# A change to a kernel

A Trainium2 kernel in raw Bass. Each change is traced through the code before it is run; then its result is given, and at the end why.

## The inputs

From the reference program:

~~~python
D_MODEL = 1024
BATCH = 1
SEQ = 512
DEPTH = 2
DEC_BATCH = 8
DEC_SEQ = 1
PAST_LEN = 1024
PAGE_SIZE = 128
N_HEADS = 16
HEAD_DIM = 64
KV_HEADS_A = 4
KV_HEADS_B = 2
G_A = N_HEADS // KV_HEADS_A
G_B = N_HEADS // KV_HEADS_B
IDX_HEADS = 8
IDX_DIM = 64
TOPK_MAX = 256
WINDOW = 128
Q_BLOCK = 128
N_BUCKETS = 32
MAX_DISTANCE = 128
D_FF = 4 * D_MODEL
ALPHA = (2 * DEPTH) ** 0.25
BETA = (8 * DEPTH) ** -0.25
N_A_LAYERS = (DEPTH + 1) // 2
N_B_LAYERS = DEPTH // 2
LN_EPS = 1e-5
NEG = -1e30
ATTN_SCALE = HEAD_DIM ** -0.5
IDX_SCALE = IDX_HEADS ** -0.5 * IDX_DIM ** -0.5
A_SIZES = [N_HEADS * HEAD_DIM, KV_HEADS_A * HEAD_DIM, KV_HEADS_A * HEAD_DIM, IDX_HEADS * IDX_DIM, IDX_DIM, IDX_HEADS]
A_IN = sum(A_SIZES)
A_SPLIT_POINTS = [int(c) for c in np.cumsum(A_SIZES)[:-1]]
B_SIZES = [N_HEADS * HEAD_DIM, KV_HEADS_B * HEAD_DIM, KV_HEADS_B * HEAD_DIM]
B_IN = sum(B_SIZES)
B_SPLIT_POINTS = [int(c) for c in np.cumsum(B_SIZES)[:-1]]
~~~

The reference program's inputs, by name, type and shape:

~~~text
x_prompt: float32 [1, 512, 1024]
x_sample: float32 [8, 1, 1024]
cache_k: float32 [1, 80, 128, 4, 64]
cache_v: float32 [1, 80, 128, 4, 64]
cache_idx_k: float32 [1, 80, 128, 64]
state_win_k: float32 [1, 8, 128, 2, 64]
state_win_v: float32 [1, 8, 128, 2, 64]
page_table: int32 [8, 8]
rel_bias_table: float32 [32, 16]
a_w_in: float32 [1, 1024, 2120]
a_w_out: float32 [1, 1024, 1024]
a_idx_ln_g: float32 [1, 64]
a_idx_ln_b: float32 [1, 64]
b_w_in: float32 [1, 1024, 1280]
b_w_out: float32 [1, 1024, 1024]
b_sink: float32 [1, 16]
ln1_g: float32 [2, 1024]
ln1_b: float32 [2, 1024]
ln2_g: float32 [2, 1024]
ln2_b: float32 [2, 1024]
mlp_w1: float32 [2, 1024, 4096]
mlp_w2: float32 [2, 4096, 1024]
~~~

## The kernel

This version passes the check below. Parts that the changes do not touch are left out, as marked.

~~~python
from contextlib import ExitStack
import math
import numpy as np
import concourse.bass as bass
from concourse import mybir
F32 = mybir.dt.float32
F32R = mybir.dt.float32r
I32 = mybir.dt.int32
BF16 = mybir.dt.bfloat16
ALU = mybir.AluOpType
ACT = mybir.ActivationFunctionType
AXX = mybir.AxisListType.X
P = 128
D = 1024
KT = D // P
SEQ, DB = 512, 8
TOK = SEQ + DB
TG = TOK // 2
NH, HD = 16, 64
PAST, PAGE = 1024, 128
NPG = PAST // PAGE
POOL_PAGES = 80
IDXH = 8
TOPK_P, TOPK_S = 128, 256
NB_, MAXD = 32, 128
ALPHA = (2 * 2) ** 0.25
NEG = -1e30
TAKEN = -3.0e38
EPS = 1e-5
QSCALE = HD ** -0.5
ISCALE = IDXH ** -0.5 * HD ** -0.5
QT = SEQ // P
NATW = HD + IDXH + 256
# ... lines 34 to 37 left out
POOL_LO = (8, 16)
# ... lines 39 to 114 left out
def bucket(dist):
    n = np.maximum(np.asarray(dist), 0)
    exact = NB_ // 2
    nf = np.maximum(n, exact).astype(np.float32)
    large = exact + (np.log(nf / np.float32(exact)) / np.float32(math.log(MAXD / exact))
                     * np.float32(NB_ - exact)).astype(np.int32)
# ... lines 121 to 127 stand in the diff
    i, j = np.arange(P)[:, None], np.arange(P)[None, :]
    c[:, C_ID:C_ID + P] = np.eye(P)
    c[:, C_ONE:C_ONE + P] = 1.0 / D
    c[:, C_CAUS:C_CAUS + P] = np.where(j <= i, 0.0, NEG)
# ... lines 132 to 138 stand in the diff
                        one_hot(P - 1 - np.arange(P))], axis=1)
    return c, np.ascontiguousarray(h)
def digit_steps():
    h = np.tile(np.arange(NH, dtype=np.uint64), DB)
# ... lines 143 to 152 left out
def program(nc, io):
    with ExitStack() as ctx:
# ... lines 155 to 157 left out
        def place(name, shape, dt=F32, at=None):
            n = int(np.prod(shape[1:]))
            if at is None:
                at = words[0]
                words[0] += (n + 7) // 8 * 8
            off = (base + 31) // 32 * 32 + 4 * at
            assert off + 4 * n <= usable, (name, off + 4 * n, usable)
            return nc.alloc_sbuf_tensor_at(name, shape, dt, offset=off)
        def sem(name):
            return ctx.enter_context(nc.semaphore(name))
        UQ = place("UQ", [P, 14, TOK])
        YA = place("YA", [P, KT, TOK], at=6 * TOK)
        SEQS = place("SEQS", [16, 640], at=12 * TOK)
        X32 = place("X32", [P, KT, TOK])
        KVX = place("KVX", [P, 2, NPG, 256], at=14 * TOK)
        xw = words[0]
        XH = place("XH", [P, KT, TOK], F32R)
        XL = place("XL", [P, KT, TOK], F32R)
        KVR = [place(f"KVR{n}", [P, NPG, 256], at=xw + n * KT // 2 * TOK) for n in range(4)]
        BT = place("BT", [P, NH, 512], at=xw + 16640)
        KVB = place("KVB", [P, 4, NPG, 256], at=xw + 16640)
        hw = words[0]
# ... lines 180 to 186 stand in the diff
        PTB = place("PTB", [P, 2, 1024], at=hw + 3072)
        OV = place("OV", [112, 2, 256], at=hw + 4104 + 1032)
        KVI = place("KVI", [P, 2, NPG, 256], at=hw)
        BT0 = place("BT0", [P, NH, P], at=0)
        MK0 = place("MK0", [P, P], BF16, at=hw + 7472)
        DG = place("DG", [P, P], at=hw + 7344)
        PD = place("PD", [P, 1025], at=hw + 4096)
        KW = BT[:, 0:DB, 0:129]
        PBB = place("PBB", [P, 2, 1024], at=0)
        words[0] = xw + 16640 + NH * 512
        KVW = place("KVW", [P, 2, NPG, 256], at=words[0])
        WHI = place("WHI", [P, 2, KT, P], F32R)
        WLO = place("WLO", [P, 2, KT, P], F32R)
# ... lines 200 to 202 left out
        PTD = place("PTD", [P, NPG, P], at=rw)
        WRAW = place("WRAW", [P, 3, KT, P], at=words[0])
        words[0] += 2 * KT * P
        NAT = place("NAT", [P, 5, NATW])
# ... lines 207 to 213 left out
        WN = place("WN", [P, KT, NATW])
        SC = place("SC", [P, 3, 512], at=ww)
        MK12 = place("MK12", [P, 640], BF16, at=ww + 1536)
        MK3 = place("MK3", [P, 512], BF16, at=hw + 7600)
        RS = place("RS", [P, 2, 512], at=ww + 1536)
        VW = place("VW", [P, DB, P], at=ww)
        QBB = place("QBB", [P, DB * 144], at=ww + 1024)
# ... lines 221 to 227 left out
        SQS = place("SQS", [P, TOK], at=ww + 1544)
        SQA = place("SQA", [P, TOK], at=ww + 2064)
# ... lines 230 to 235 stand in the diff
        HHX = place("HHX", [P, 3, 4, TG], F32R, at=0)
        HLX = place("HLX", [P, 3, 4, TG], F32R, at=14 * TOK)
# ... lines 238 to 242 left out
        CST = place("CST", [P, C_END])
# ... lines 244 to 247 left out
        TREP = place("TREP", [NB_, P])
        LNP = place("LNP", [P, 4, 2, KT])
# ... lines 250 to 261 stand in the diff
        KST = place("KST", [P, 5, 6])
        KMV = place("KMV", [P, 5, 2])
# ... lines 264 to 273 left out
        slot_hi = (WHI[:, 0], WHI[:, 1], WQ[:, 0], WK[:, 0],
                   WBT[:, 0:KT, 0:P], WBT[:, 0:KT, P:2 * P])
# ... lines 276 to 282 left out
        PS = ctx.enter_context(nc.psum_tensor("PS", [P, 8, 512], F32))
        PSF = PS[:].rearrange("p a b -> p (a b)")
# ... lines 285 to 298 left out
        toe_out, toe_skew = sem("toe_out"), sem("toe_skew")
        toe_in = [sem(f"toe_in{t}") for t in range(QT)]
# ... lines 301 to 305 left out
        ev_act, ev_dve = sem("ev_act"), sem("ev_dve")
# ... lines 307 to 309 left out
        nat_mm, nat_ev = sem("nat_mm"), sem("nat_ev")
        kstat, ksd, kid = sem("kstat"), sem("ksd"), sem("kid")
# ... lines 312 to 317 stand in the diff
        r_ind, r_dig, ord_in = sem("r_ind"), sem("r_dig"), sem("ord_in")
        wd_ready, wb_ev = sem("wd_ready"), sem("wb_ev")
# ... lines 320 to 338 left out
        z_nat, z_qb, bwin = sem("z_nat"), sem("z_qb"), sem("bwin")
# ... lines 340 to 368 left out
        def load_page(eng, n, pg):
            fetch_page(eng, n, pg, page_number(eng, n, pg))
# ... lines 371 to 406 left out
        def _(sp):
# ... lines 408 to 428 left out
            sp.dma_start(bseq, SEQS[:]).then_inc(toe_out, 16)
# ... lines 430 to 442 left out
            sp.wait_ge(toe_out, 16)
            sp.dma_start(bass.AP(tensor=bskew.tensor, offset=0,
                                 ap=[[NH * SKEW + P // QUART, QUART], [SKEW, NH], [1, 640]]),
                         bass.AP(tensor=bseq.tensor, offset=0,
                                 ap=[[0, QUART], [640, NH], [1, 640]])).then_inc(toe_skew, 16)
            early(POOL_LO[0] // 2, 1)
            sp.wait_ge(toe_skew, 16)
            sp.wait_ge(is_relu, 3 * IDXH)
            sp.wait_ge(ds_mm, 3)
# ... lines 452 to 454 left out
            for u in range(POOL_LO[0] + 2, POOL_LO[1]):
                sp.wait_ge(lo_pool, LO_PIECES * (u - 1 - POOL_LO[0]))
# ... lines 457 to 469 left out
            sp.dma_start(io["vp"], NAT[:, 0:QT, HD + IDXH:NATW]).then_inc(outs, 16)
            sp.dma_start(io["vs"], NAT[0:DB, 4, HD + IDXH:NATW]).then_inc(outs, 16)
# ... lines 472 to 484 left out
            sp.dma_start(io["wkT"], UQ[:, 4, SEQ - P:SEQ]).then_inc(outs, 16)
            sp.dma_start(io["wv"], NAT[:, QT - 1, 0:P]).then_inc(outs, 16)
            later_units(B_IN // 2 + 4)
            for b in range(DB):
                sp.dma_start(VW[P - 1:P, b, :], NAT[b:b + 1, 4, 0:P]).then_inc(vwin_in, 16)
# ... lines 490 to 505 left out
        def _(pool):
            nc.gpsimd.memset(NAT[:, 4, :], 0.0).then_inc(z_nat, 1)
            nc.gpsimd.memset(QB[:], 0.0).then_inc(z_qb, 1)
            pool.wait_ge(pt_in, 16)
            for half in range(2):
                for c in range(4 - half * IDX_SP):
                    for pg in range(NPG):
                        load_index_page(pool, half, c, pg, idx_in)
            def low_part(u, slot):
                pool.wait_ge(hi_done, u + 1)
                for q in range(LO_PIECES):
                    k = slice(q * KT // LO_PIECES, (q + 1) * KT // LO_PIECES)
                    nc.gpsimd.tensor_tensor(WLO[:, slot, k], WRAW[:, slot, k],
                                            WHI[:, slot, k].bitcast(F32),
                                            ALU.subtract).then_inc(lo_pool, 1)
            for n in (6, 7):
# ... lines 522 to 535 stand in the diff
                low_part(u, u % 2)
            pool.wait_ge(bt_back, 16 * 4)
            for h in range(NH):
                nc.gpsimd.tensor_tensor(BT[:, h, 256:512], BT[:, h, 256:512],
                                        CST[:, C_WIN:C_WIN + 2 * P], ALU.add
                                        ).then_inc(bwin, 1)
        @block.tensor
        def _(pe):
            def unit(u, slot, hi, lo, waits=None, apart=False):
                w_hi, w_lo = (RNH, RNL) if apart else (WHI, WLO)
                for k in range(KT):
                    if waits and k in waits:
                        waits[k]()
                    for w, parts in ((w_hi, (hi, lo)), (w_lo, (hi,))):
                        tile = w[:, S1 + k // 4, k % 4, :] if apart else w[:, slot, k, :]
                        for x in parts:
                            for g in range(2):
                                mm = pe.matmul(PS[:, 2 * slot + g, 0:TG], tile,
# ... lines 554 to 556 left out
                    if u == A_OUT - 1 and k == KT // 2 - 1:
                        mm.then_inc(x_used, 1)
                mm.then_inc(unit_done, 1)
# ... lines 560 to 568 left out
            def wait_lo(u):
                if u < POOL_LO[0]:
                    pe.wait_ge(lo_dve, u + 1)
                elif u < POOL_LO[1]:
                    pe.wait_ge(lo_pool, LO_PIECES * (u + 1 - POOL_LO[0]))
                else:
                    pe.wait_ge(lo_dve, u + 1 - LO_SKIP)
            def part(bank, slot, k, g, hi, lo, done=None):
                for w, parts in ((slot_hi[slot], (hi, lo)), (slot_lo[slot], (hi,))):
                    for x in parts:
                        mm = pe.matmul(PS[:, bank, 0:TG], w[:, k, :],
# ... lines 580 to 582 left out
                if k == KT - 1 and done is not None:
                    mm.then_inc(done, 1)
            def first_mean(n, ev):
                pe.wait_ge(ev_dve, ev + 1)
                for g in range(2):
                    mm = pe.matmul(PS[:, 4 + g, 0:TG], ones, YA[:, 0, TG * g:TG * g + TG],
                                   start=True, stop=True)
                mm.then_inc(mp_mm, 1)
# ... lines 591 to 647 left out
            def mlp(n, base, ev_base):
# ... lines 649 to 669 left out
                def sevens(c):
# ... lines 671 to 705 left out
                    def product(p, block, ks):
# ... lines 707 to 711 left out
                        for k in ks:
                            hidden_block(p, block, k)
                            for w, x, first in ((RNH, hi, True), (RNH, lo, False),
                                                (RNL, hi, False)):
                                mm = pe.matmul(PS[:, bank, 0:TG], w[:, at, k, :], x[:, k, :],
                                               start=(first and k == 0), stop=(k == 3 and w is RNL))
                        if ks[-1] == 3:
                            mm.then_inc(unit_done if block in (A12, A22) else prod, 1)
# ... lines 720 to 746 left out
            def prompt_attention(tn, ktile, vtile, between=None, masked=False, ahead=None):
# ... lines 748 to 760 left out
                def logits(i):
# ... lines 762 to 774 left out
                    for e, g, at in tn.heads_at(i):
                        r = slice(HD * e, HD * e + HD)
                        at += tn.logits_at(i)
                        mm = pe.matmul(PSF[:, at:at + w],
# ... lines 779 to 781 left out
                    mm.then_inc(qk_mm, 1)
                def turn(i):
# ... lines 784 to 789 left out
                    for e, g, at in tn.heads_at(i):
                        for o in range(at, at + (hi - lo) * P, P):
                            mm = pe.transpose(PSF[:, 2048 + o:2048 + o + P],
                                              tn.pb[i % 3][:, o:o + P], ident)
                    mm.then_inc(pt_mm, 1)
                def output(i):
# ... lines 796 to 800 left out
                    for kb in range(hi - lo):
                        for e in range(2):
                            probs = tn.ptb[i % 2][:, 512 * e:512 * e + pairs * w].rearrange(
                                "p (g w) -> p g w", w=w)
                            mm = pe.matmul(PS[HD * e:HD * e + HD, 6 + i % 2, 0:pairs * P],
# ... lines 806 to 808 left out
                    mm.then_inc(o_mm, 1)
# ... lines 810 to 826 left out
            for k in range(KT):
                if k % 2 == 0:
                    pe.wait_ge(x_in[k // 2], 32)
                for t in range(5):
                    m = P if t < QT else DB
                    mm = pe.matmul(PS[0:m, t, 0:NATW], X32[:, k, t * P:t * P + m], WN[:, k, :],
                                   start=(k == 0), stop=(k == KT - 1))
                    if k == KT - 1:
                        mm.then_inc(nat_mm, 1)
# ... lines 836 to 841 left out
            items = [(t, h) for t in range(1, QT) for h in range(IDXH)]
            spans = ((0, 512), (512, 1024), (1024, 1025))
            def index_scores(n0, n1):
                for n in range(n0, n1):
                    t, h = items[n]
                    if n >= 4:
                        pe.wait_ge(is_relu, n - 3)
                    r = slice(HD * (h % 2), HD * (h % 2) + HD)
                    pe.matmul(PS[:, 4 + n % 4, 0:(t + 1) * P],
                              UQ[r, h // 2, t * P:(t + 1) * P], KIT[r, 0:(t + 1) * P],
                              start=True, stop=True).then_inc(is_mm, 1)
            def sample_scores():
                pe.wait_ge(is_relu, len(items))
                pe.wait_ge(qib_ready, 1)
# ... lines 856 to 864 stand in the diff
                    pe.wait_ge(ds_relu, n + 1)
                    mm = pe.matmul(PSF[:, 2048 + c0:2048 + c1], WB[:], SR[:, c0:c1],
                                   start=True, stop=True)
                mm.then_inc(ds_sum, 1)
            def digit(slot):
                if slot in SLOT_OF:
                    r = SLOT_OF.index(slot)
                    pe.wait_ge(r_ind, r + 1)
                    pe.matmul(PS[:, 7, r:r + 1], CST[:, C_BLK:C_BLK + P], IND[:],
                              start=True, stop=True).then_inc(r_dig, 1)
            for u in range(STATIC_UNITS):
                if u == 2:
                    pe.wait_ge(kid, 1)
                    for t in range(QT):
                        pe.transpose(PS[:, 4, t * P:(t + 1) * P],
                                     KID[:, t, :, :].rearrange("p a d -> p (a d)"), ident)
                    pe.transpose(PS[:, 5, 0:DB], KID[0:DB, 4, :, :].rearrange("p a d -> p (a d)"),
# ... lines 882 to 888 stand in the diff
                    pe.wait_ge(ev_act, 4)
                if u == 6:
                    sample_scores()
                wait_lo(u)
                if u >= 2:
# ... lines 894 to 901 stand in the diff
                    between = {0: lambda: digit(slot), 4: lambda: digit(slot + 1)}
                unit(u, u % 2, XH, XL, between)
            pe.wait_ge(ds_ev, 1)
            for c0, c1 in spans:
                pe.matmul(PSF[:, 2048 + c0:2048 + c1], TREP[:], ohd[:, c0:c1], start=True,
                          stop=False)
            pe.wait_ge(qb_ready, 1)
            for gp in range(2):
                if gp:
                    pe.wait_ge(qb_ready, 2)
                for quad in (range(0, 4), range(4, 8)):
# ... lines 913 to 915 left out
                    for c0 in (0, 512, 1024):
                        for n in quad:
# ... lines 918 to 920 left out
                            if c0 < 1024:
                                mm = pe.matmul(PSF[r, 2048 + c0:2048 + c0 + 512], q,
# ... lines 923 to 925 left out
                                if gp == 1 and c0 == 512:
                                    mm.then_inc(kv_used, 1)
                            else:
                                mm = pe.matmul(PSF[r, 3072:3073], q,
                                               UQ[:, 4 + gp, SEQ + b:SEQ + b + 1],
                                               start=False, stop=end)
            mm.then_inc(dl_mm, 1)
            def sample_out(b):
                return PS[32 * (b % 4):32 * (b % 4) + NH, 6 + b // 4, 0:256]
            def sample_values():
# ... lines 936 to 947 left out
                for quad in (range(0, 4), range(4, 8)):
                    for b in quad:
                        wait_kv(DB + b)
                    for k in range(NPG):
                        for b in quad:
                            mm = pe.matmul(sample_out(b), PTD[:, k, NH * b:NH * b + NH],
                                           kv_place(DB + b)[:, k, :], start=False,
                                           stop=(k == NPG - 1))
                            if k == NPG - 1:
                                mm.then_inc(kv_used, 1)
            pe.wait_ge(idr_ready, 1)
            def sample_a(i):
                if i == -1:
                    sample_values()
                if i == 0:
                    pe.wait_ge(ov_ev, 2)
                    for q in range(2):
                        for gp in range(2):
                            o = 256 * q + 128 * gp
                            mm = pe.transpose(PS[:, 7, o:o + 112], OV[:, q, gp * P:(gp + 1) * P],
                                              CST[0:112, 0:112])
                    mm.then_inc(do_mm, 1)
# ... lines 970 to 979 left out
            def turn_values():
                for t in range(QT):
                    pe.transpose(PS[:, 4, t * P:(t + 1) * P], UQ[:, 5, t * P:(t + 1) * P], ident)
                pe.transpose(PS[0:DB, 5, 0:P], UQ[:, 5, SEQ:TOK], ident).then_inc(vt_mm, 1)
            def input_tiles(j):
# ... lines 985 to 994 left out
                for k in range(k0, k0 + 4):
                    for w, parts in ((WHI, (XH, XL)), (WLO, (XH,))):
                        for x in parts:
                            for g in range(2):
                                mm = pe.matmul(PS[:, g, 0:TG], w[:, l % 2, k, :],
# ... lines 1000 to 1002 left out
                if k0:
                    mm.then_inc(unit_done, 1)
            def sample_b(i):
                if i == 10:
# ... lines 1007 to 1009 left out
                    for b in range(DB):
                        mm = pe.matmul(PS[:, 1, 0:P], QBB[:, b * P:(b + 1) * P],
                                       KW[:, b, 1:129], start=False, stop=(b == DB - 1))
                    mm.then_inc(dl_mm, 1)
# ... lines 1014 to 1016 left out
                if i == 13:
                    pe.wait_ge(dt_ev, 3)
                    pe.wait_ge(vwin_in, 16 * DB)
                    for b in range(DB):
                        mm = pe.matmul(PS[:, 1, P + b * NH:P + (b + 1) * NH], VW[:, b, :],
                                       PTDB[:, b * NH:(b + 1) * NH], start=True, stop=True)
                    mm.then_inc(do_mm, 1)
# ... lines 1024 to 1046 left out
        def _(act):
# ... lines 1048 to 1055 left out
            def mlp(n, base, ev_base, nxt):
# ... lines 1057 to 1060 left out
                def rectify(c, m, amid=None, after_high=None):
# ... lines 1062 to 1068 left out
                    nc.scalar.activation(RL[:].rearrange("p (g t) -> p g t", g=2),
                                         src, ACT.Relu).then_inc(relu_done, 1)
# ... lines 1071 to 1089 left out
                def start_sums(g, *ks):
# ... lines 1091 to 1093 left out
                    for k in ks:
                        nc.scalar.activation(YA[:, k:k + 2, c], X32[:, k:k + 2, c], ACT.Copy,
                                             scale=float(ALPHA)).then_inc(ya_init, 1)
# ... lines 1097 to 1127 left out
                def first_tiles():
                    pair = 4 * SEVEN * layer
                    def relu(m):
# ... lines 1131 to 1133 left out
                        nc.scalar.activation(RL[:].rearrange("p (g t) -> p g t", g=2),
                                             quad_banks(m), ACT.Relu).then_inc(relu_done, 1)
# ... lines 1136 to 1188 left out
            def last_units(n, b, ev, nxt):
# ... lines 1190 to 1217 left out
                def odd(g, q):
                    c = slice(TG * g, TG * g + TG)
                    act.wait_ge(scaled, 8 * n + 4 * g + q + 1)
                    for k in range(2 * q + even_on_dve(n, g, q), 2 * q + 2):
                        ins = nc.scalar.activation(X32[:, k, c], YA[:, k, c], ACT.Identity,
                                                   scale=LNP[:, n, 0, k:k + 1],
# ... lines 1224 to 1239 left out
                nc.scalar.activation(MP[:].rearrange("p (g t) -> p g t", g=2), PS[:, 4:6, 0:TG],
                                     ACT.Copy, scale=float(KT)).then_inc(mp_ev, 1)
# ... lines 1242 to 1366 left out
            for t in range(5):
                m = P if t < QT else DB
                act.wait_ge(nat_mm, t + 1)
                nc.scalar.activation(NAT[0:m, t, :], PS[0:m, t, 0:NATW], ACT.Copy
                                     ).then_inc(nat_ev, 1)
            act.wait_ge(seq_mm, 1)
            nc.scalar.activation(SEQS[:], PSF[0:16, 3072:3072 + 640], ACT.Copy
                                 ).then_inc(seq_ev, 1)
# ... lines 1375 to 1404 stand in the diff
                else:
                    nc.scalar.activation(UQ[:, u, :].rearrange("p (g t) -> p g t", g=2),
                                         banks(u % 2), ACT.Copy, scale=QSCALE
                                         ).then_inc(ev_act, 1)
                if u == 2:
                    act.wait_ge(kit_mm, 1)
                    nc.scalar.activation(KIT[:, 0:512], PS[:, 4, :], ACT.Copy
                                         ).then_inc(kit_ev, 1)
                    nc.scalar.activation(KIT[:, 512:520], PS[:, 5, 0:DB], ACT.Copy
# ... lines 1414 to 1421 stand in the diff
                    act.dma_start(io["kis"], KID[0:DB, 4, 0, :]).then_inc(outs, 16)
                if u == 8:
                    act.wait_ge(outs, 16 * 2)
                    act.wait_ge(ikn_ready, 1)
                    with act.Fori(0, 4) as pg:
                        load_page(act, 12, pg)
                if 6 <= u < 8:
                    with act.Fori(4 * (u % 2), 4 * (u % 2) + 4) as pg:
                        load_page(act, 2, pg)
            nc.scalar.activation(PNEW[0:1, 0:1], EPSC[0:1, :], ACT.Exp)
            load_values(act, 2, numbers)
            def load_bias(t):
                c0, c1 = 384 - P * t, 512 - P * t
# ... lines 1435 to 1474 left out
            for j in range(4):
                act.wait_ge(unit_done, B_IN + j + 1)
                nc.scalar.activation(UQ[:, 4 + j, :].rearrange("p (g t) -> p g t", g=2),
                                     quad_banks(j), ACT.Copy,
                                     scale=QSCALE if j >= 2 else 1.0).then_inc(ev_act, 1)
# ... lines 1480 to 1483 left out
            nc.scalar.activation(NAT[0:DB, 4, 0:P], PS[0:DB, 5, 0:P], ACT.Copy).then_inc(vt_ev, 1)
            def query_evict(j):
                if j % 2 and j < 12:
                    l = 4 + j // 2
                    act.wait_ge(unit_done, B_IN + l + 1)
                    nc.scalar.activation(UQ[:, 4 + l, :].rearrange("p (g t) -> p g t", g=2),
                                         banks(0), ACT.Copy, scale=QSCALE).then_inc(ev_act, 1)
# ... lines 1491 to 1514 left out
        def _(dve):
# ... lines 1516 to 1521 left out
            def low_part(u, slot):
                if isinstance(u, int):
                    dve.wait_ge(hi_done, u + 1)
                V.tensor_tensor(WLO[:, slot], WRAW[:, slot], WHI[:, slot].bitcast(F32),
                                ALU.subtract).then_inc(lo_dve, 1)
            def banks(slot):
                return PS[:, 2 * slot:2 * slot + 2, 0:TG]
            def mlp(n, base, ev_base, nxt):
# ... lines 1530 to 1617 left out
                def weight_sum(sv, p, block):
# ... lines 1619 to 1628 left out
                    elif block == S1:
                        dve.wait_ge(s_sum, 3 * q + 1)
                        V.tensor_tensor(SRAW[:].rearrange("p s k m -> p s (k m)"),
                                        WRAW[:, 1:3, 0:4].rearrange("p s k m -> p s (k m)"),
                                        a22.rearrange("p (o k) m -> p o (k m)", o=1).broadcast_to(
                                            [P, 2, 4 * P]), ALU.add).then_inc(s_sum, 1)
# ... lines 1635 to 1653 left out
                def take(sv, p, block):
# ... lines 1655 to 1658 left out
                    if block in (A12, A22):
                        to = YA[:, 2 * p + (block == A22), :].rearrange("p (g t) -> p g t", g=2)
                    else:
                        to = SUM1[:, p:p + 1, :] if block == A11 else SUM56[:, p]
# ... lines 1663 to 1729 left out
                for m in range(8):
# ... lines 1731 to 1738 left out
                    if m < len(steps):
                        if m:
                            dve.wait_ge(comb, 7 * layer + m)
                        to, more = steps[m]
                        V.tensor_tensor(to, to, more, ALU.add).then_inc(comb, 1)
# ... lines 1744 to 1746 left out
            def last_units(n, b, ev, residual, nxt):
# ... lines 1748 to 1764 left out
                def tile(k, pre):
# ... lines 1766 to 1768 left out
                    V.tensor_tensor(ya, ya, banks(k % 2), ALU.add).then_inc(ev_dve, 1)
# ... lines 1770 to 1778 left out
                def add_y(k, c):
                    dve.wait_ge(ys_done, sums[0])
                    V.tensor_tensor(YS[:, c], YS[:, c], YA[:, k, c], ALU.add).then_inc(ys_done, 1)
                    sums[0] += 1
                squares = [9 * n]
                def add_square(src, c, done):
# ... lines 1785 to 1787 left out
                    V.tensor_tensor(SQS[:, c], SQS[:, c], src, ALU.add).then_inc(sqs_done, 1)
# ... lines 1789 to 1837 left out
                if residual:
                    V.scalar_tensor_tensor(out=halves(YA[:, 0, :]), in0=halves(X32[:, 0, :]),
                                           scalar=float(ALPHA), in1=banks(0), op0=ALU.mult,
                                           op1=ALU.add).then_inc(ev_dve, 1)
# ... lines 1842 to 1855 left out
                V.tensor_tensor(YS[:], YA[:, 0, :], YA[:, 1, :], ALU.add).then_inc(ys_done, 1)
# ... lines 1857 to 1933 left out
            def prompt_attention(tn, sink, between=None, split=None):
                n0 = tn.n0
                def softmax_in(i):
# ... lines 1937 to 1945 left out
                    for j, (e, g, at) in enumerate(tn.heads_at(i)):
                        off = 384 - t * P + lo * P
                        h = b_heads(p + g)[e] if sink else a_heads(p + g)[e]
                        add = BT[:, h, off:off + w] if t or sink else BT0[:, h, :]
                        lg = tn.logits_at(i) + at
                        ins = V.tensor_tensor_reduce(out=tn.pb[i % 3][:, at:at + w],
                                                     in0=PSF[:, lg:lg + w], in1=add,
                                                     scale=1.0, scalar=TAKEN,
# ... lines 1954 to 1997 left out
                for i in range(tn.N + 1):
# ... lines 1999 to 2008 left out
                    if between:
                        between(i)
# ... lines 2011 to 2019 left out
            for u in range(2):
                low_part(u, u)
# ... lines 2022 to 2030 stand in the diff
            after(ins)
            for t in range(5):
# ... lines 2033 to 2038 left out
            def over_d(ap):
                return ap.rearrange("p (t o) -> p t o", o=1).broadcast_to([P, 5, HD])
            def over_t(ap):
                return ap.rearrange("p (o d) -> p o d", o=1).broadcast_to([P, 5, HD])
            after(V.tensor_tensor(z, NAT[:, :, 0:HD], over_d(KMV[:, :, 0]), ALU.subtract))
            after(V.tensor_tensor(z, z, over_d(KSD[:]), ALU.mult))
            after(V.tensor_tensor(z, z, over_t(IGB[:, 0, :]), ALU.mult))
            after(V.tensor_tensor(z, z, over_t(IGB[:, 1, :]), ALU.add))
            V.tensor_copy(KID[:, :, 1, :], z).then_inc(kid, 1)
            def sample_queries():
                dve.wait_ge(kit_ev, 2)
                dve.wait_ge(idx_in, 16 * NPG * (8 - IDX_SP))
                dve.wait_ge(idx_sp, 16 * NPG * IDX_SP)
                for half in range(2):
                    r = slice(HD * half, HD * half + HD)
                    ins = V.tensor_copy(
                        IK[r, :, 1024:1025],
                        KIT[r, SEQ:TOK].rearrange("p (c s) -> p c s", s=2)[:, :, half:half + 1])
# ... lines 2057 to 2063 stand in the diff
                            "p f (c s) -> p c s f", s=2)
                        ins = V.tensor_copy(qv[HD * half:HD * half + HD, :, 8 * half + par:
                                               8 * half + par + 8:2][:, :, 0:4], src[:, :, half, :])
                ins.then_inc(qib_ready, 1)
            items = [(t, h) for t in range(1, QT) for h in range(IDXH)]
            for u in range(2, 6):
# ... lines 2070 to 2080 stand in the diff
                if h == 0:
                    ins = V.tensor_scalar(SC[:, t - 1, 0:w], RS[:, n % 2, 0:w], wi, None, ALU.mult)
                else:
                    ins = V.scalar_tensor_tensor(out=SC[:, t - 1, 0:w], in0=RS[:, n % 2, 0:w],
                                                 scalar=wi, in1=SC[:, t - 1, 0:w],
# ... lines 2086 to 2092 stand in the diff
                after(V.scalar_tensor_tensor(out=d, in0=d, scalar=float(ISCALE), in1=caus,
                                             op0=ALU.mult, op1=ALU.add))
            V.tensor_copy(MK0[:], caus).then_inc(top_p, 1)
            left = [(t, i, half) for t in range(1, QT) for i in range(TOPK_P // 8)
                    for half in range(2)]
            def prompt_halves(count):
                for _ in range(min(count, len(left))):
# ... lines 2100 to 2105 stand in the diff
                    if i == TOPK_P // 8 - 1:
                        to_mask(sc, masks[t]).then_inc(top_p, 1)
            def prompt_rounds(count):
                prompt_halves(2 * count)
            def count_from(src, junk, r, threshold):
# ... lines 2111 to 2117 stand in the diff
                if r:
                    after(V.tensor_tensor(TB[:, 1:2], TB[:, 0:1], HSB[:, r:r + 1], ALU.bitwise_xor))
                count_from(DS[:], MSK[:], r, TF[:, 1:2] if r else HSF[:, 0:1])
                prompt_rounds(1)
# ... lines 2122 to 2141 left out
            for i in range(STEPS):
                r = DIGITS + i
                if i:
                    after(V.tensor_tensor(TF[:, 1:2], TF[:, 0:1], HSF[:, r:r + 1], ALU.add))
                count_from(MSK[:], DS[:], r, TF[:, 1:2] if i else HSF[:, r:r + 1])
                prompt_rounds(1 if i else 2)
                dve.wait_ge(r_dig, r + 1)
                if i:
                    after(V.scalar_tensor_tensor(out=TF[:, 0:1], in0=PS[:, 7, r:r + 1],
                                                 scalar=STEP[i], in1=TF[:, 0:1], op0=ALU.mult,
                                                 op1=ALU.add))
                else:
                    after(V.tensor_scalar(TF[:, 0:1], PS[:, 7, r:r + 1], STEP[0], None, ALU.mult))
# ... lines 2155 to 2161 stand in the diff
                for gp in range(2):
                    for e in range(2):
                        r = slice(HD * e, HD * e + HD)
                        k0, k1 = max(j0 - 4 * gp, 0), min(j1 - 4 * gp, 4)
                        if k0 < k1:
                            o = gp * 136 + 4 * e
                            src = UQ[r, 6 + 4 * gp + k0:6 + 4 * gp + k1, SEQ:TOK].rearrange(
                                "p j b -> p b j")
                            ins = V.tensor_copy(qv[r, :, o + k0:o + k1], src)
                return ins
            dve.wait_ge(ev_act, 10)
            queries(0, 4).then_inc(qb_ready, 1)
            dve.wait_ge(ev_act, A_OUT - 1)
# ... lines 2175 to 2181 stand in the diff
                    after(V.tensor_tensor_reduce(out=PD[:], in0=logits, in1=MSK[:], scale=1.0,
                                                 scalar=TAKEN, op0=ALU.add, op1=ALU.max,
# ... lines 2184 to 2189 left out
            def sample_normalise(n, probs, sink):
                dve.wait_ge(d_exp, n)
                if sink:
                    after(V.tensor_tensor(DST[:, 2:3], DST[:, 2:3], DST[:, 3:4], ALU.add))
# ... lines 2194 to 2223 left out
            dve.wait_ge(bwin, NH)
# ... lines 2225 to 2228 left out
            def sample_b(i):
                if i == 2:
                    V.memset(QBB[:], 0.0).then_inc(z_qb, 1)
# ... lines 2232 to 2235 left out
                if i == 9:
                    dve.wait_ge(ev_act, A_OUT + 10)
                    dve.wait_ge(z_qb, 3)
# ... lines 2239 to 2340 left out
~~~

## The check

Each version is built for the chip and then run in the instruction-level simulator with its race detector on. The run must end, and the outputs must be finite and agree with the reference within bounds. A version can fail by a data race, a semaphore race, a deadlock, NaN or inf, wrong values, a read of memory that it has not written, or a refusal by the build. The simulator fills memory that was never written with NaN and refuses most reads of bytes that still belong to an earlier tile.

## Change 1, to the kernel above

~~~diff
--- before.py
+++ after.py
@@ -121,7 +121,7 @@
     return np.where(n < exact, n, np.minimum(large, NB_ - 1))
 def one_hot(dist):
     return (np.arange(NB_)[:, None] == bucket(dist)[None, :]).astype(np.float32)
-C_ID, C_ONE, C_CAUS, C_WIN, C_WD, C_BLK, C_SAM, C_END = 0, 128, 256, 384, 640, 704, 832, 840
+C_ID, C_ONE, C_CAUS, C_WIN, C_WD, C_BLK, C_SAM, C_END = 0, 128, 256, 384, 640, 768, 896, 904
 H_SEQ, H_DEC, H_WIN, H_END = 0, 640, 640 + 1025, 640 + 1025 + 128
 def constants():
     c = np.zeros((P, C_END), np.float32)
@@ -132,7 +132,8 @@
     dist = i + P - np.arange(2 * P)[None, :]
     c[:, C_WIN:C_WIN + 2 * P] = np.where((dist >= 0) & (dist < P), 0.0, NEG)
     for b in range(DB):
-        c[b, C_WD + 8 * b:C_WD + 8 * b + 8] = 1.0
+        at = C_WD + 32 * (b // 2) + 8 * (b % 2)
+        c[b, at:at + IDXH] = 1.0
         c[NH * b:NH * b + NH, C_SAM + b] = 1.0
         c[NH * b + 1:NH * b + NH, C_BLK + NH * b:C_BLK + NH * b + NH] = 1.0
     h = np.concatenate([one_hot(511 - np.arange(640)), one_hot(PAST - np.arange(PAST + 1)),
@@ -180,7 +181,7 @@
         HH = place("HH", [P, KT, TOK], F32R)
         HL = place("HL", [P, KT, TOK], F32R)
         IK = place("IK", [P, 4, 1025], at=hw)
-        SR = place("SR", [HD, 1025], at=hw + 4104)
+        SR = place("SR", [P, 1025], at=hw + 4104)
         ORD = place("ORD", [P, 1025], at=hw + 4104)
         QB = place("QB", [P, 2176], at=hw + 4104 + 1032)
         PB = place("PB", [P, 3, 1024], at=hw)
@@ -230,6 +231,7 @@
         SQB = place("SQB", [P, TOK], at=rw + TOK)
         WQ = place("WQ", [P, 2, KT, P], F32R, at=0)
         WK = place("WK", [P, 2, KT, P], F32R, at=kw)
+        RS3 = place("RS3", [P, IDXH - 1, 4 * P], at=7 * TOK)
         WBT = place("WBT", [P, NH, 512], F32R, at=xw + 16640)
         RNH = place("RNH", [P, 8, 4, P], F32R, at=xw + 16640)
         RNL = place("RNL", [P, 8, 4, P], F32R, at=xw + 16640 + 8 * 512)
@@ -250,12 +252,12 @@
         IGB = place("IGB", [P, 2, HD])
         SNK = place("SNK", [P, NH])
         SND = place("SND", [P, 1])
-        WB = place("WB", [HD, P])
+        WB = place("WB", [P, P])
         HSF = place("HSF", [P, 16])
         TF = place("TF", [P, 4])
         CNT = place("CNT", [P, 1])
         IND = place("IND", [P, 1])
-        WD = place("WD", [DB, HD])
+        WD = place("WD", [DB, P])
         PT = place("PT", [1, 64], I32)
         EPSC = place("EPSC", [P, 1])
         TBL = place("TBL", [P, 1])
@@ -312,6 +314,7 @@
         kit_mm, kit_ev = sem("kit_mm"), sem("kit_ev")
         seq_mm, seq_ev = sem("seq_mm"), sem("seq_ev")
         is_mm, is_relu, is_acc = sem("is_mm"), sem("is_relu"), sem("is_acc")
+        is_scaled, is_pool = sem("is_scaled"), sem("is_pool")
         qib_ready, ikn_ready = sem("qib_ready"), sem("ikn_ready")
         ds_mm, ds_relu, ds_sum = sem("ds_mm"), sem("ds_relu"), sem("ds_sum")
         ds_ev = sem("ds_ev")
@@ -522,14 +525,23 @@
                 for pg in range(NPG):
                     load_page(pool, n, pg)
             numbers = page_numbers(pool, 1, V_HALF + V_LATE)
-            pool.wait_ge(ds_mm, 3)
-            nc.gpsimd.memset(QB[:], 0.0).then_inc(z_qb, 1)
-            for pg in range(4):
-                load_page(pool, 3, pg)
+            def add_heads(h0, h1):
+                for h in range(h0, h1):
+                    pool.wait_ge(is_scaled, h + 1)
+                    if h > 1:
+                        pool.wait_ge(is_pool, h - 1)
+                    nc.gpsimd.tensor_tensor(SC[:, 2, :], SC[:, 2, :], RS3[:, h - 1, :], ALU.add
+                                            ).then_inc(is_pool, 1)
+            add_heads(1, 4)
             for u in range(POOL_LO[0], A_OUT):
                 low_part(u, u % 2)
-                if u < POOL_LO[0] + 4:
-                    load_page(pool, 3, 4 + u - POOL_LO[0])
+                if u == POOL_LO[0]:
+                    add_heads(4, IDXH)
+                    nc.gpsimd.memset(QB[:], 0.0).then_inc(z_qb, 1)
+                else:
+                    for pg in range(2 * (u - POOL_LO[0] - 1), 2 * (u - POOL_LO[0])):
+                        if pg < NPG:
+                            load_page(pool, 3, pg)
             load_first_values(pool, 1, numbers)
             load_values(pool, 1, numbers)
             for u in range(A_OUT, POOL_LO[1]):
@@ -856,9 +868,9 @@
                 pe.wait_ge(ikn_ready, 1)
                 for c0, c1 in spans:
                     for c in range(4):
-                        mm = pe.matmul(PSF[0:HD, 2048 + c0:2048 + c1],
-                                       QB[:, HD * c:HD * c + HD], IK[:, c, c0:c1],
-                                       start=(c == 0), stop=(c == 3))
+                        r = slice(32 * c, 32 * c + 32)
+                        mm = pe.matmul(PSF[r, 2048 + c0:2048 + c1], QB[:, r], IK[:, c, c0:c1],
+                                       start=True, stop=True)
                     mm.then_inc(ds_mm, 1)
             def sample_sums():
                 for n, (c0, c1) in enumerate(spans):
@@ -882,7 +894,7 @@
                                  CST[0:DB, 0:DB])
                     pe.wait_ge(wd_ready, 1)
                     pe.wait_ge(seq_ev, 1)
-                    pe.transpose(PS[0:HD, 6, 0:DB], WD[:], CST[0:DB, 0:DB]).then_inc(kit_mm, 1)
+                    pe.transpose(PS[:, 6, 0:DB], WD[:], CST[0:DB, 0:DB]).then_inc(kit_mm, 1)
                 if u == 5:
                     pe.wait_ge(kit_ev, 2)
                     pe.wait_ge(wb_ev, 1)
@@ -894,8 +906,8 @@
                     pe.wait_ge(ev_act, u - 1)
                 slot = 2 * (u - 6)
                 if u == 5:
-                    between = {k: (lambda k=k: index_scores(3 * k, 3 * k + 3))
-                               for k in range(KT)}
+                    between = {k: (lambda k=k: index_scores(4 * k, 4 * k + 4))
+                               for k in range(len(items) // 4)}
                 elif u == 6:
                     between = {2: sample_sums}
                 else:
@@ -1375,30 +1387,42 @@
             act.wait_ge(kstat, 1)
             nc.scalar.activation(KSD[:], KMV[:, :, 1], ACT.Sqrt, bias=EPSC[:]).then_inc(ksd, 1)
             items = [(t, h) for t in range(1, QT) for h in range(IDXH)]
+            def weigh_last_tile():
+                act.wait_ge(is_relu, 3 * IDXH)
+                for h in range(IDXH):
+                    x = RS3[:, h - 1, :] if h else SC[:, 2, :]
+                    nc.scalar.activation(x, x, ACT.Copy, scale=NAT[:, 3, HD + h:HD + h + 1]
+                                         ).then_inc(is_scaled, 1)
             for u in range(STATIC_UNITS):
                 if u == 5:
                     for n, (t, h) in enumerate(items):
                         act.wait_ge(is_mm, n + 1)
-                        if n >= 2:
+                        if 2 <= n < 2 * IDXH:
                             act.wait_ge(is_acc, n - 1)
-                        nc.scalar.activation(RS[:, n % 2, 0:(t + 1) * P],
-                                             PS[:, 4 + n % 4, 0:(t + 1) * P], ACT.Relu
+                        if n == 2 * IDXH:
+                            act.wait_ge(toe_out, 16)
+                        to = (RS[:, n % 2, 0:(t + 1) * P] if t < 3 else
+                              RS3[:, h - 1, :] if h else SC[:, 2, :])
+                        nc.scalar.activation(to, PS[:, 4 + n % 4, 0:(t + 1) * P], ACT.Relu
                                              ).then_inc(is_relu, 1)
                 if u == 6:
                     numbers = page_numbers(act, 2, V_HALF + V_LATE)
                     for n, (c0, c1) in enumerate(((0, 512), (512, 1024), (1024, 1025))):
                         act.wait_ge(ds_mm, n + 1)
-                        nc.scalar.activation(SR[:, c0:c1], PSF[0:HD, 2048 + c0:2048 + c1],
+                        nc.scalar.activation(SR[:, c0:c1], PSF[:, 2048 + c0:2048 + c1],
                                              ACT.Relu).then_inc(ds_relu, 1)
                     act.wait_ge(ds_sum, 1)
                     nc.scalar.activation(DS[:], PSF[:, 2048:2048 + 1025], ACT.Copy,
                                          scale=float(ISCALE)).then_inc(ds_ev, 1)
                     act.dma_start(ORD[:], io["ord"]).then_inc(ord_in, 16)
+                    weigh_last_tile()
                 if u == A_OUT - 1:
                     load_first_values(act, 2, numbers)
                 act.wait_ge(unit_done, u + 1)
                 if u + 2 < A_OUT:
                     high_part(u + 2, u % 2)
+                if u >= 7:
+                    act.wait_ge(is_pool, min(u - 6, IDXH - 1))
                 if u < 6:
                     nc.scalar.activation(UQ[:, u, :].rearrange("p (g t) -> p g t", g=2),
                                          banks(u % 2), ACT.Copy).then_inc(ev_act, 1)
@@ -1414,8 +1438,8 @@
                                          ).then_inc(kit_ev, 1)
                     nc.scalar.activation(
                         WB[:].rearrange("p (b h) -> p b h", b=DB),
-                        PS[0:HD, 6, 0:DB].rearrange("p (b o) -> p b o", o=1).broadcast_to(
-                            [HD, DB, NH]), ACT.Copy).then_inc(wb_ev, 1)
+                        PS[:, 6, 0:DB].rearrange("p (b o) -> p b o", o=1).broadcast_to(
+                            [P, DB, NH]), ACT.Copy).then_inc(wb_ev, 1)
                 if u == 3:
                     act.wait_ge(kid, 1)
                     act.dma_start(io["kip"], KID[:, 0:QT, 0, :]).then_inc(outs, 16)
@@ -2022,9 +2046,9 @@
             dve.wait_ge(nat_ev, 5)
             dve.wait_ge(cst_in, 16 * 10)
             V.tensor_copy(IDR[:], ident).then_inc(idr_ready, 1)
-            V.tensor_tensor(WD[:].rearrange("p (b h) -> p b h", b=DB),
-                            NAT[0:DB, 4:5, HD:HD + IDXH].broadcast_to([DB, DB, IDXH]),
-                            CST[0:DB, C_WD:C_WD + HD].rearrange("p (b h) -> p b h", b=DB),
+            V.tensor_tensor(WD[:].rearrange("p (b h) -> p b h", h=IDXH),
+                            NAT[0:DB, 4:5, HD:HD + IDXH].broadcast_to([DB, P // IDXH, IDXH]),
+                            CST[0:DB, C_WD:C_WD + P].rearrange("p (b h) -> p b h", h=IDXH),
                             ALU.mult).then_inc(wd_ready, 1)
             for t in range(5):
                 ins = V.bn_stats(KST[:, t, :], NAT[:, t, 0:HD])
@@ -2057,7 +2081,7 @@
                 ins.then_inc(ikn_ready, 1)
                 dve.wait_ge(z_qb, 1)
                 dve.wait_ge(ev_act, 4)
-                qv = QB[:, 0:320].rearrange("p (c x) -> p c x", x=80)
+                qv = QB[:, 0:P].rearrange("p (c x) -> p c x", x=32)
                 for half in range(2):
                     for par in range(2):
                         src = UQ[HD * par:HD * par + HD, 0:4, SEQ:TOK].rearrange(
@@ -2070,11 +2094,7 @@
                 low_part(u, u % 2)
             def to_mask(sc, mask):
                 return V.tensor_scalar(mask, sc, -2.0e38, NEG, ALU.is_gt, ALU.mult)
-            for n, (t, h) in enumerate(items):
-                if n == 8:
-                    low_part(6, 0)
-                if n == 16:
-                    sample_queries()
+            for n, (t, h) in enumerate(items[:2 * IDXH]):
                 dve.wait_ge(is_relu, n + 1)
                 w = (t + 1) * P
                 wi = NAT[:, t, HD + h:HD + h + 1]
@@ -2086,7 +2106,11 @@
                                                  op0=ALU.mult, op1=ALU.add)
                 ins.then_inc(is_acc, 1)
                 dve.wait_ge(is_acc, n + 1)
-            for t in range(1, QT):
+            sample_queries()
+            low_part(6, 0)
+            def finish_scores(t):
+                if t == 3:
+                    dve.wait_ge(is_pool, IDXH - 1)
                 V.tensor_scalar(SC[:, t - 1, 0:t * P], SC[:, t - 1, 0:t * P], float(ISCALE), None,
                                 ALU.mult)
                 d = SC[:, t - 1, t * P:(t + 1) * P]
@@ -2100,6 +2124,8 @@
                     t, i, half = left.pop(0)
                     sc = SC[:, t - 1, 0:(t + 1) * P]
                     if half == 0:
+                        if i == 0:
+                            finish_scores(t)
                         after(V.max(MX8[:], sc))
                         continue
                     after(V.match_replace(sc, MX8[:], sc, TAKEN))
@@ -2111,7 +2137,7 @@
                 after(V.tensor_scalar(junk, src, threshold, None, ALU.is_ge, ALU.add,
                                       accum_out=CNT[:]))
                 V.tensor_scalar(IND[:], CNT[:], TOPK_S - 0.5, None, ALU.is_ge).then_inc(r_ind, 1)
-            prompt_rounds(10)
+            prompt_rounds(5)
             low_part(7, 1)
             dve.wait_ge(ds_ev, 1)
             for r in range(DIGITS):
@@ -2155,7 +2181,7 @@
             V.tensor_scalar(MSK[:], MSK[:], TF[:, 0:1], NEG, ALU.is_lt, ALU.mult
                             ).then_inc(mask_done, 1)
             dve.wait_ge(mask_done, 1)
-            prompt_rounds(5)
+            prompt_rounds(7)
             dve.wait_ge(z_qb, 2)
             qv = QB[:].rearrange("p (b x) -> p b x", x=272)
             def queries(j0, j1):
@@ -2175,7 +2201,7 @@
             queries(4, 7)
             dve.wait_ge(ev_act, A_OUT)
             queries(7, 8).then_inc(qb_ready, 1)
-            prompt_rounds(5)
+            prompt_rounds(8)
             def sample_max(n, logits, sink):
                 dve.wait_ge(dl_mm, n)
                 if n == 1:
~~~

### Trace

1. Hunks in order.
- `C_BLK`, `C_SAM`, `C_END` move up by 64; `CST` grows 256 B.
- `constants`: WD mask columns become `C_WD + 32*(b//2) + 8*(b%2)`.
- `SR` goes from 64 to 128 partitions.
- `RS3` is new: [P, 7, 512] at word `7 * TOK`, over `UQ`.
- `WB` goes to 128 partitions; `WD` to [8, 128].
- Semaphores `is_scaled`, `is_pool` are new.
- Pool: `add_heads` is new; the QB memset, the pages of 3 and the `ds_mm` wait move or go.
- PE: sample scores in four 32-partition outputs; wider WD transpose; four index scores per k.
- ACT: last-tile relu into `RS3` and `SC[:, 2]`, `weigh_last_tile`, `is_pool` wait before evictions; wider SR and WB.
- DVE: WD product, `qv` pitch 32, 16 items instead of 24, `finish_scores` moved, rounds 5/7/8.

2. Constants and WD. `C_WD` 640 plus 128 gives 768 = `C_BLK`; plus 128 gives 896; plus 8 gives 904. For b=7, at = 640+96+8 = 744, ending at 752, inside the block. The WD product has shapes [8,16,8] in all three operands. Growth is 256 B each for `CST` and `WD`, small; the total cannot be formed.

3. Do the query columns match the WD rows? `qv` is `QB[:, 0:P]` with x=32, written at `8*half + par + 2j` for block c, that is sequence b = 2c+half and head 2j+par. WD has sequence b at 32*(b//2)+8*(b%2). They agree. Columns 16 to 31 of each block are zero from the first QB memset, so rows 16 to 31 of each quadrant come out 0, and their WB weight is 0 too. No unwritten row reaches the WB matmul: SR is written in all 128 partitions from PSUM rows that the four matmuls write.

4. The four matmuls write `PSF[32c:32c+32]` with `start=True, stop=True`. Does one clear another's bits? The Trainium skill's PSUM page puts the zero region at bank × quadrants written, so each c has its own. Output starts of 0/32/64/96 are legal column tiles. The reader waits on `ds_mm`, attached to the last of the four, and matmuls complete in program order. The wide transpose `PS[:, 6, 0:DB]` still follows `seq_ev`, and `wb_ev` is awaited at u == 5. This closes.

5. The removed `pool.wait_ge(ds_mm, 3)`: can the second QB memset hit PE's read of QB? The memset now follows `add_heads(4, IDXH)`, whose last wait is `is_scaled >= 8`. ACT increments it in `weigh_last_tile`, after `act.wait_ge(ds_sum, 1)`, and PE's `ds_sum` follows all `ds_mm` matmuls. Ordered. `z_qb` still counts to 2 before `queries`.

6. Index score counts. 24 items in groups of four fill k = 0..5. First: n=0 needs nothing. n=4 waits `is_relu >= 1`; n=23 waits 20. ACT's `is_acc` wait for n=2..15 is 1..14, and DVE increments 16 times. At n=16 ACT waits `toe_out >= 16`, which covers the DMA read of `SEQS` (words 6240 to 6880, inside RS3). DVE's `RS` reads end with item 15; `MK12` over RS is written later by DVE itself. Fine.

7. Is there a cycle? Pool blocks in `add_heads(1, 4)` until `is_scaled >= 4`, hence on `ds_sum`. That needs unit 6 to begin: `wait_lo(6)` wants `lo_dve >= 7`, from DVE's `low_part(6, 0)`, which follows `sample_queries`. Its inputs (`idx_in`, first `z_qb`, `ev_act >= 4`) are earlier. Pool's `low_part(8)` wants `hi_done >= 9`, given by ACT at u=6 after `unit_done >= 7`, before any `is_pool` wait. ACT at u=10 wants `is_pool >= 4`, which follows that. DVE's `is_pool >= 7` in `finish_scores(3)` needs nothing later. No cycle. Rounds: 5+7+8 = 20, as 10+5+5.

8. SC[:, 2] passes from ACT (relu, then weigh, after `is_relu >= 24`) to Pool (h=1 waits `is_scaled >= 2`) and through Pool with `is_pool >= h-1`, then to DVE at `is_pool >= 7`. All operands are SBUF, legal for GpSimd. Ordered.

9. RS3 against UQ. RS3 starts at word 7*520 = 3640 with pitch `4 * P` = 512; UQ's pitch is `TOK` = 520.
- RS3 row 0: 3640 to 4152. Row 1: 4152 to 4664. Row 2: 4664 to 5176.
- UQ slot 7: 3640 to 4160. Slot 8: 4160 to 4680.
So UQ slot 7 covers row 0 and the first 8 words of row 1. Slot 8 reaches 16 words into row 2. In general slot 7+m needs rows 0..m+1 released, that is `is_pool >= m+2`.

10. The wait is `act.wait_ge(is_pool, min(u - 6, IDXH - 1))`. At u=7 it is 1, which means h=1 has finished reading row 0. Then the `else` branch writes `UQ[:, u, :]`, two groups of 260, all 520 columns, including words 4152 to 4160. Row 1 is read by Pool's h=2: `nc.gpsimd.tensor_tensor(SC[:, 2, :], SC[:, 2, :], RS3[:, h - 1, :], ALU.add)`, whose completion is `is_pool == 2`.

11. Does anything else put Pool's h=2 before the eviction of unit 7? ACT also waits `unit_done >= 8`. PE's unit 7 goes through `wait_lo(7)`: 7 < `POOL_LO[0]`, so `lo_dve >= 8`, from DVE's `low_part(7, 1)` after `prompt_rounds(5)`. Those ten halves are all t=1 (32 halves per tile), so `finish_scores(3)` with its `is_pool` wait has not come. PE's `digit(2)` and `digit(3)` wait on `r_ind`, from early DVE digits, with 32 rounds needed before t=3. `ev_act >= 6` is ACT's own. ACT's `high_part` for u=9 rests on lines left out; SP's printed `lo_pool` wait starts with u=10. No printed line links unit 7 to Pool's second add.

12. Later slots. u=8 waits 2 but needs 3: unit 8 needs `lo_pool` pieces issued by Pool after h=3, so Pool's queue gives at least issue order there; the GPSIMD page says that consecutive Pool instructions are no barrier between cores, though each core serves its own partitions in turn. u=9 needs h=4; `lo_pool` for unit 9 comes after all seven adds. u=13 waits 7, the full count. The unprotected place is therefore u=7.

13. In practice Pool's second add probably ends well before 48 matmuls of unit 7, so values may come out right; but that is timing, not order. The race detector looks for ordering, and the 8 words of row 1, read by Pool and written by ACT, have none. The other changes (quadrant scores, QB reuse, SC handover, counts) close. Forecast: a data race on words 4152 to 4160, between the eviction into `UQ[:, 7, 512:520]` and the read of `RS3[:, 1, 0:8]`.

Verdict before the run: it fails with a data race (chance of passing: 17 in 100).

### Result

The version failed with a data race.

~~~text
RaceCondition: Single-core race (core 0)
WRITE(UQ_49) without proper synchronization with prior op READ(RS3_109) which is Pool instruction #73, but this WRITE is only synchronized with Pool instructions through #72.
Prior Instruction I-2347 :  PL TensorTensor wait:S[is_pool]>=1 out=[dt.float32@SC_91_set+1024:[[1536, 128], [1, 512]]] in=[dt.float32@SC_91_set+1024:[[1536, 128], [1, 512]], dt.float32@RS3_109_set+512:[[3584, 128], [1, 512]]] op=AluOpType.add  update:S[is_pool]++1
Current Instruction I-11449 : ACT Activation wait:S[is_pool]>=1 out=[dt.float32@UQ_49_set+3640:[[7280, 128], [1, 520]]] in=[dt.float32@PS_set+1024:[[4096, 128], [512, 2], [1, 260]], 0, 0.125, 0] func=ActivationFunctionType.Copy  update:S[ev_act]++1
~~~

## Trying a fix

Steps 9 to 11 found it: I-11449, `wait:S[is_pool]>=1`, writes `UQ` slot 7 (+3640, 520 words), while I-2347, Pool #73, reads `RS3` row 1 (+512). The repair must supply `is_pool >= u - 5`, capped at 7, for every slot.

~~~diff
--- before.py
+++ after.py
@@ -1423,5 +1423,5 @@
                     high_part(u + 2, u % 2)
                 if u >= 7:
-                    act.wait_ge(is_pool, min(u - 6, IDXH - 1))
+                    act.wait_ge(is_pool, min(u - 5, IDXH - 1))
                 if u < 6:
                     nc.scalar.activation(UQ[:, u, :].rearrange("p (g t) -> p g t", g=2),
~~~

Slot 7+m touches rows up to m+1, so counts 2 to 7 cover units 7 to 12 and 7 covers the rest. Counts 2 and 3 come from `add_heads(1, 4)`; count 4 follows unit 8's low parts, which need only `hi_done >= 9`, given at u=6, so no cycle appears. Space is unchanged. The remaining risk is a second race hidden by this one, in left-out placements or the moved page loads. Chance of passing: 84 in 100.

The patched version passed the check.

The run confirms that the race is gone and that no second fault or deadlock was behind it (not run on a chip). The patch cures the fault: each eviction from unit 7 on waits for the adds whose rows its slot covers. It gives up one add of overlap for unit 7. "The repair must supply `is_pool >= u - 5`" is too strong: rows of `TOK` words in `RS3`, with 512 of them used, would let `u - 6` stand by the same count.

## Why change 1 failed

The rule comes from the code and the message: a write must be ordered, here by its wait on `is_pool`, after every earlier reader of every word it covers. Before the change Pool read nothing over `UQ`: the last tile's scores went through `RS`, and DVE added them.

The values on a chip could be wrong too. The Trainium skill's architecture page calls unsynchronised access by two engines to the same memory a real hazard. Whether it strikes depends on timing, and was not run.

The trace in hindsight. The forecast was right, and steps 9 and 10 decided it. One detail of step 5 is inexact: the last wait of `add_heads(4, IDXH)` is `is_pool >= 6`, which comes just after `is_scaled >= 8`; its conclusion stands. Recounted: slot 8 needs a count of 3, slot 9 needs 4, and the third tile starts after 32 rounds, as written.

Step 11 left `high_part` for u = 9 open, since its lines are left out; the result settles that it gives no order. Step 12 noted short waits for later slots. In the patched version the count of the wait itself suffices for each of them, without leaning on Pool's queue. Step 13's remark that the add probably ends early was a guess and is not run.

To carry over. When a scratch buffer is laid over slots of another and released row by row by a counter, compare the two row pitches in words: a shorter row lets a slot's write reach into the next row, which the counter has not yet freed.
